# A change to a kernel

A Trainium2 kernel in raw Bass. Each change is traced through the code before it is run; then its result is given, and at the end why.

## The inputs

From the reference program:

~~~python
D_MODEL = 1024
BATCH = 1
SEQ = 256
DEPTH = 1
MEM_LEN = 256
ATT_HEADS = 8
ATT_HEAD_DIM = 64
ATT_WIDTH = ATT_HEADS * ATT_HEAD_DIM
MOBA_BLOCK = 256
MOBA_TOPK = 3
QUERY_CHUNK = 32
REL_BUCKETS = 32
REL_MAX_DIST = 128
CONV_WIDTH = D_MODEL // 2
CONV_K = 3
XATT_HEADS = 4
XATT_HEAD_DIM = 128
XATT_WIDTH = XATT_HEADS * XATT_HEAD_DIM
N_BRANCH = 3
N_EXPERTS = 32
TOP_K = 4
D_EXPERT = D_MODEL
SWIGLU_LIMIT = 7.0
SWIGLU_ALPHA = 1.702
ROUTE_BLOCK = 128
EPS = 1e-5
NEG = -1e30
IN_COLS = 3 * ATT_WIDTH + 3 * CONV_WIDTH + XATT_WIDTH + N_BRANCH * D_MODEL
kernel_name = "hybrid_moba_shortconv_xattn_moe"
_drawn_inputs = setup_inputs
def setup_inputs(seed: int = 0) -> dict:
    key = jax.random.key(seed)
    ks = jax.random.split(key, 24)
    f32 = jnp.float32
    L = DEPTH
    def nrm(k, shape, fan_in):
        return jax.random.normal(k, shape, f32) * (fan_in ** -0.5)
    def gain(k, shape):
        return 1.0 + 0.05 * jax.random.normal(k, shape, f32)
    return {
        "x": jax.random.normal(ks[0], (BATCH, SEQ, D_MODEL), f32),
        "mem": jax.random.normal(ks[1], (BATCH, MEM_LEN, D_MODEL), f32),
        "rel_bias": 0.3 * jax.random.normal(ks[2], (REL_BUCKETS, ATT_HEADS), f32),
        "norm_mix_g": gain(ks[3], (L, D_MODEL)),
        "w_in": nrm(ks[4], (L, D_MODEL, IN_COLS), D_MODEL),
        "b_gate": 0.1 * jax.random.normal(ks[5], (L, N_BRANCH, D_MODEL), f32),
        "conv_w": nrm(ks[6], (L, CONV_K, CONV_WIDTH), CONV_K),
        "norm_mem_g": gain(ks[7], (L, D_MODEL)),
        "w_mem_kv": nrm(ks[8], (L, D_MODEL, 2 * XATT_WIDTH), D_MODEL),
        "w_br_att": nrm(ks[9], (L, ATT_WIDTH, D_MODEL), ATT_WIDTH),
        "w_br_conv": nrm(ks[10], (L, CONV_WIDTH, D_MODEL), CONV_WIDTH),
        "w_br_xatt": nrm(ks[11], (L, XATT_WIDTH, D_MODEL), XATT_WIDTH),
        "w_out": nrm(ks[12], (L, D_MODEL, D_MODEL), D_MODEL),
        "norm_ffn_g": gain(ks[13], (L, D_MODEL)),
        "w_router": nrm(ks[14], (L, D_MODEL, N_EXPERTS), D_MODEL),
        "b_router": 0.01 * jax.random.normal(ks[15], (L, N_EXPERTS), f32),
        "w_gu": nrm(ks[16], (L, N_EXPERTS, D_MODEL, 2 * D_EXPERT), D_MODEL),
        "b_gu": 0.01 * jax.random.normal(ks[17], (L, N_EXPERTS, 2 * D_EXPERT), f32),
        "w_down": nrm(ks[18], (L, N_EXPERTS, D_EXPERT, D_MODEL), D_EXPERT),
        "b_down": 0.01 * jax.random.normal(ks[19], (L, N_EXPERTS, D_MODEL), f32),
        "norm_final_g": gain(ks[20], (D_MODEL,)),
    }
def setup_inputs(seed=0):
    import zlib
    import numpy as np
    out = dict(_drawn_inputs(seed))
    spreads = {}
    factors = {'norm_mem_g': 3.748, 'b_router': 3.136, 'b_gu': 8.0, 'b_down': 8.0}
    for name, (base, spread) in spreads.items():
        noise = np.random.default_rng([zlib.crc32(name.encode()), seed]).standard_normal(out[name].shape)
        drawn = base * np.exp(spread * noise) if base else spread * noise
        out[name] = __import__('jax').numpy.asarray(drawn.astype(out[name].dtype))
    for name, factor in factors.items():
        out[name] = (out[name] * factor).astype(out[name].dtype)
    return out
~~~

## The kernel

This version passes the check below. Parts that the changes do not touch are left out, as marked.

~~~python
import concourse.bass as bass
from concourse import mybir
import numpy as np
import math
from contextlib import ExitStack
P = 128
D = 1024
S = 256
M = 256
ATT_H, ATT_D = 8, 64
X_H, X_D = 4, 128
CONV = 512
E = 32
TOPK = 4
BUCKETS = 32
MAX_DIST = 128
EPS = 1e-5
NEG = -1e30
LIMIT = 7.0
ALPHA = 1.702
F = D
KC = D // P
TT = S // P
SLOTS = 64
PASSES = S // SLOTS
STEPS = PASSES * E
TOEP = 3 * P - 1
RING = 16
PIECE = 2048
DRING = 4
QA, KA, VA, CB, CC, CU, QX, GL = 0, 512, 1024, 1536, 2048, 2560, 3072, 3584
PROJ = ([("w_in", QA), ("w_in", QA + 256), ("w_in", KA), ("w_in", KA + 256),
# ... lines 33 to 36 left out
BRANCHES = [(1, "w_br_conv"), (0, "w_br_att"), (2, "w_br_xatt")]
GROUPS = [(b, w, half) for b, w in BRANCHES for half in range(2)]
N_PROJ = len(PROJ)
N_MIX = N_PROJ + 3 * len(GROUPS) + 4
HEADS = ATT_H + X_H
def shape_constants():
    c = np.zeros((P, 4 * P + STEPS + 1), np.float32)
    c[:, 0:P] = np.eye(P)
    c[:, P:2 * P] = np.triu(np.ones((P, P)), 1)
    c[:, 2 * P:3 * P] = np.tile(np.arange(SLOTS), 2)[None]
    for s in range(STEPS + 1):
        c[s % E, 3 * P + s] = 1.0
        c[E + s % E, 3 * P + s] = 1.0
    c[:, 3 * P + STEPS + 1:] = np.eye(P)[::-1]
    hot = np.zeros((BUCKETS + 1, TOEP), np.float32)
    exact = BUCKETS // 2
    for i in range(TOEP):
        dist = 2 * P - 1 - i
        if dist < 0:
            hot[BUCKETS, i] = 1.0
        elif dist < exact:
            hot[dist, i] = 1.0
        else:
            large = exact + int(math.log(dist / exact) / math.log(MAX_DIST / exact) * (BUCKETS - exact))
            hot[min(large, BUCKETS - 1), i] = 1.0
    return c, hot
def trunk_layer(nc, a, out, scratch):
    ctx = ExitStack()
    with ctx:
        build(nc, a, out, scratch, ctx)
def build(nc, a, out, scratch, ctx):
    fp32 = mybir.dt.float32
    i32 = mybir.dt.int32
    u32 = mybir.dt.uint32
    ALU = mybir.AluOpType
    ACT = mybir.ActivationFunctionType
    AX = mybir.AxisListType
    def sb(name, shape, dt=fp32):
        return nc.alloc_sbuf_tensor(name, shape, dt)
    ring = sb("ring", [P, RING, PIECE])
    dring = sb("dring", [P, DRING, PIECE])
    region_x = sb("region_x", [P, 2048])
    region_h = sb("region_h", [P, 2048])
    region_r = sb("region_r", [P, 6152])
    consts = sb("consts", [P, 3 * P + STEPS + 1])
    ones = sb("ones", [P, P])
    cols = sb("cols", [P, 60])
    stats = sb("stats", [P, 3, HEADS, 2])
    norm = sb("norm", [P, 4, 8])
    more_i32 = sb("more_i32", [1, 1], i32)
    best_u = sb("best_u", [P, TT, 8], u32)
    ident = consts[:, 0:P]
    before = consts[:, P:2 * P]
    slot_no = consts[:, 2 * P:3 * P]
    pick = consts[0:2 * E, 3 * P:]
    g_mix, g_mem, g_ffn = cols[:, 0:8], cols[:, 8:16], cols[:, 16:24]
    b_gate = cols[:, 24:48]
    conv_w = cols[:, 48:60]
# ... lines 95 to 100 left out
    x_nat = region_x[:, :].rearrange("p (t d) -> p t d", t=TT)
# ... lines 102 to 109 left out
    bias = region_r[:, 0:2048].rearrange("p (h k) -> p h k", h=ATT_H)
# ... lines 111 to 114 left out
    flip = region_r[:, 3072:3072 + P]
    sig = region_r[:, 5128:5640]
    prod = region_r[:, 5640:6152]
    rows = region_r[0:60, 5128:5256]
    table = region_r[0:BUCKETS + 1, 5256:5264]
    hot = region_r[0:BUCKETS + 1, 5264:5264 + TOEP]
    bias_of_dist = region_r[0:ATT_H, 5650:5650 + TOEP]
    squares2 = region_r[:, 2048:4096].rearrange("p (t d) -> p t d", t=TT)
    b_gu = region_r[0:2 * E, 0:1024]
    b_down = region_r[0:E, 1024:2048]
    y_sb = region_r[:, 1024:1536]
    hidT = region_r[:, 1536:2048]
    xg = region_r[:, 2048:2560].rearrange("p (c s) -> p c s", c=KC)
    g_sb = region_r[:, 2560:3072]
    sg = region_r[:, 3072:3584]
# ... lines 130 to 132 left out
    wexp = region_r[:, 4354:4354 + 2 * (STEPS + 1)].rearrange("p (t s) -> p t s", t=TT)
    gat = region_r[:, 4612:4612 + TT * SLOTS].rearrange("p (t s) -> p t s", t=TT)
    sca = region_r[:, 4740:4740 + TT * P].rearrange("p (t s) -> p t s", t=TT)
    scaT = region_r[:, 4996:4996 + TT * P].rearrange("p (t s) -> p t s", t=TT)
    sel = region_r[0:2 * E, 5252:5252 + SLOTS]
    logit = region_r[:, 5316:5380].rearrange("p (t e) -> p t e", t=TT)
    mask = region_r[:, 5380:5444].rearrange("p (t e) -> p t e", t=TT)
    hit = region_r[:, 5444:5476]
# ... lines 141 to 149 left out
    bank = [nc.alloc_psum_tensor(f"bank{n}", [P, 512], fp32) for n in range(8)]
    acc = [bank[0:2], bank[2:4]]
    gate_ps, lin_ps, tr_ps, y_ps = bank[4], bank[5], bank[6], bank[7]
    def sem(name):
        return ctx.enter_context(nc.semaphore(name))
    x_in = [sem(f"x_in{t}") for t in range(TT)]
    mem_in = [sem(f"mem_in{t}") for t in range(TT)]
    const_in, rows_in, bias_in, scratch_out = sem("const_in"), sem("rows_in"), sem("bias_in"), sem("scratch_out")
    x_again_in, expert_bias_in, router_in = sem("x_again_in"), sem("expert_bias_in"), sem("router_in")
    final_gain_in, out_done = sem("final_gain_in"), sem("out_done")
    piece_in = [sem(f"piece_in{n}") for n in range(RING)]
    down_in = [sem(f"down_in{n}") for n in range(DRING)]
    pieces_used, downs_used = sem("pieces_used"), sem("downs_used")
# ... lines 163 to 165 left out
    h2T_done, logits_done, rank_done = sem("h2T_done"), sem("logits_done"), sem("rank_done")
    wexpT_done, acc_open, acc_done = sem("wexpT_done"), sem("acc_open"), sem("acc_done")
    gathered, scaT_done, hidT_done, scattered = sem("gathered"), sem("scaT_done"), sem("hidT_done"), sem("scattered")
    table_set, cols_sb, dist_sb, mean_done, normed = sem("table_set"), sem("cols_sb"), sem("dist_sb"), sem("mean_done"), sem("normed")
    bias_sb = sem("bias_sb")
    hT_sb, proj_sb, att_scores_read, top_ready = sem("hT_sb"), sem("proj_sb"), sem("att_scores_read"), sem("top_ready")
    probs_ready, merged_sb, x2_sb, h2_sb, h2T_sb = sem("probs_ready"), sem("merged_sb"), sem("x2_sb"), sem("h2_sb"), sem("h2T_sb")
    best_ready, mask_sb, weights_sb, wexpT_sb = sem("best_ready"), sem("mask_sb"), sem("weights_sb"), sem("wexpT_sb")
    passes_ready = sem("passes_ready")
    gat_ready, sca_ready, sel_ready, xg_sb = sem("gat_ready"), sem("sca_ready"), sem("sel_ready"), sem("xg_sb")
    g_ready, up_read, hid_half, hid_ready = sem("g_ready"), sem("up_read"), sem("hid_half"), sem("hid_ready")
    sum_ready, fin_sb, dve_step = sem("sum_ready"), sem("fin_sb"), sem("dve_step")
    sq_done, root_done, exp_done, probsT_sb = sem("sq_done"), sem("root_done"), sem("exp_done"), sem("probsT_sb")
    y_att_sb, gates_sb, router_exp = sem("y_att_sb"), sem("gates_sb"), sem("router_exp")
    sig_ready, scaT_sb, hidT_sb, y_ready = sem("sig_ready"), sem("scaT_sb"), sem("hidT_sb"), sem("y_ready")
    block = ctx.enter_context(nc.Block())
    @block.sync
    def _(sp):
        def mixer_piece(p, src, chunks):
            if p >= RING:
                sp.wait_ge(pieces_used, p - RING + 1)
            dst = ring[:, p % RING, :].rearrange("p (c n) -> p c n", c=chunks)
            sp.dma_start(dst, src).then_inc(piece_in[p % RING], 16)
        for t in range(TT):
            sp.dma_start(x_nat[:, t, :], a["x"][0, t * P:(t + 1) * P, :]).then_inc(x_in[t], 16)
        p = 0
        for name, col in PROJ:
            if p == 4:
                for t in range(TT):
                    sp.dma_start(mem_nat[:, t, :], a["mem"][0, t * P:(t + 1) * P, :]).then_inc(mem_in[t], 16)
            mixer_piece(p, a[name][0, :, col:col + 256].rearrange("(c p) n -> p c n", p=P), KC)
            p += 1
        for b, name, half in GROUPS:
# ... lines 199 to 209 left out
        def expert_up(expert, slot0, uses):
            for c in range(KC):
                sp.wait_ge(pieces_used, uses + c)
                sp.dma_start(ring[:, slot0 + c, :],
                             a["w_gu"][0, bass.ds(expert, 1), c * P:(c + 1) * P, :].rearrange("e p n -> (e p) n"))\
                  .then_inc(piece_in[slot0 + c], 16)
        def expert_down(expert, uses):
            for j in range(DRING):
                if uses is not None:
                    sp.wait_ge(downs_used, uses + j)
                sp.dma_start(dring[:, j, :].rearrange("p (c n) -> p c n", c=2),
                             a["w_down"][0, bass.ds(expert, 1), j * 256:(j + 1) * 256, :]
                             .rearrange("e (c p) n -> p (e c) n", p=P)).then_inc(down_in[j], 16)
# ... lines 223 to 241 left out
        for t in range(TT):
            sp.wait_ge(fin_sb, t + 1)
            sp.dma_start(out[0, t * P:(t + 1) * P, :], x2[:, t, :]).then_inc(out_done, 16)
        sp.wait_ge(out_done, 16 * TT)
    @block.gpsimd
    def _(pool):
        pool.wait_ge(dist_sb, 1)
        pool.dma_start(scratch[:, 0:TOEP], bias_of_dist).then_inc(scratch_out, 16)
        pool.wait_ge(scratch_out, 16)
        for h in range(ATT_H):
            pool.dma_start(bias[:, h, :], bass.AP(scratch.tensor, h * 384, [[1, P], [1, 2 * P]]))\
                .then_inc(bias_in, 16)
        pool.wait_ge(att_scores_read, ATT_H)
        for half in range(2):
            pool.dma_start(b_gu[half * E:(half + 1) * E, :], a["b_gu"][0, :, half * F:(half + 1) * F])\
                .then_inc(expert_bias_in, 16)
        pool.dma_start(b_down, a["b_down"][0]).then_inc(expert_bias_in, 16)
        pool.wait_ge(merged_sb, 2 * len(GROUPS))
        pool.dma_start(w_rt, a["w_router"][0].rearrange("(c p) e -> p c e", p=P)).then_inc(router_in, 16)
        pool.dma_start(b_rt, a["b_router"].broadcast_to([P, E])).then_inc(router_in, 16)
    @block.scalar
    def _(act):
        act.dma_start(consts[:, :], a["consts"][:, 0:3 * P + STEPS + 1]).then_inc(const_in, 16)
        act.dma_start(flip, a["consts"][:, 3 * P + STEPS + 1:]).then_inc(rows_in, 16)
        for k, name in enumerate(("norm_mix_g", "norm_mem_g", "norm_ffn_g")):
            act.dma_start(rows[8 * k:8 * k + 8, :], a[name].rearrange("o (r c) -> (o r) c", c=P)).then_inc(rows_in, 16)
        act.dma_start(rows[24:48, :], a["b_gate"][0].rearrange("b (r c) -> (b r) c", c=P)).then_inc(rows_in, 16)
        act.dma_start(rows[48:60, :], a["conv_w"][0].rearrange("b (r c) -> (b r) c", c=P)).then_inc(rows_in, 16)
        act.dma_start(table[0:BUCKETS, :], a["rel_bias"]).then_inc(rows_in, 16)
        act.dma_start(hot, a["hot"]).then_inc(rows_in, 16)
        def square_sums(src, into, n, t):
            act.activation(into[:, t, :], src[:, t, :], ACT.Square, accum_out=norm[:, n, t:t + 1]).then_inc(sq_done, 1)
        def root(n):
            act.wait_ge(mean_done, n + 1)
            act.activation(norm[:, n, 4:6], norm[:, n, 2:4], ACT.Sqrt).then_inc(root_done, 1)
        for n, (src, loaded) in enumerate(((x_nat, x_in), (mem_nat, mem_in))):
            for t in range(TT):
# ... lines 279 to 298 left out
        def probsT_copy(hh):
            act.wait_ge(probsT_done, hh + 1)
            n = 384 if hh < ATT_H else 512
            act.activation(probsT[hh % 2][:, 0:n], bank[4][:, 0:n], ACT.Copy).then_inc(probsT_sb, 1)
        def pv_copy(hh):
            if hh < ATT_H and hh % 2 == 0:
                return
            u, dst = (hh // 2, qk[:, hh // 2, :]) if hh < ATT_H else (hh - ATT_H // 2, qx[:, hh - ATT_H, :])
            act.wait_ge(pv_done, u + 1)
            act.activation(dst, bank[5][:, (u % 2) * 256:(u % 2) * 256 + 256], ACT.Copy).then_inc(y_att_sb, 1)
        def heads(j, lo, hi):
            if lo <= j < hi:
                exp(j)
            if lo <= j - 2 < hi:
                probsT_copy(j - 2)
            if lo <= j - 3 < hi:
                pv_copy(j - 3)
# ... lines 316 to 341 left out
        with act.Fori(0, more * (E // 2) + E // 2) as i:
            for u in range(2):
                s = i * 2 + u
                act.wait_ge(g_ready, s + 1)
                act.activation(sg, g_sb, ACT.Sigmoid, scale=ALPHA).then_inc(sig_ready, 1)
                act.wait_ge(scaT_done, s + 1)
                act.wait_ge(scattered, s + 1)
                act.activation(scaT.rearrange("p t s -> p (t s)"), y_ps[:, 0:TT * P], ACT.Copy).then_inc(scaT_sb, 1)
                act.wait_ge(hidT_done, s + 1)
                act.activation(hidT, tr_ps[:, :], ACT.Copy).then_inc(hidT_sb, 1)
                act.wait_ge(downs_used, (s + 1) * DRING)
                act.activation(y_sb, y_ps[:, :], ACT.Copy).then_inc(y_ready, 1)
        for t in range(TT):
            act.wait_ge(sum_ready, t + 1)
            square_sums(x2, h2, 3, t)
            act.wait_ge(mean_done, 4 + t)
            act.activation(norm[:, 3, 4 + t:5 + t], norm[:, 3, 2 + t:3 + t], ACT.Sqrt).then_inc(root_done, 1)
    @block.vector
    def _(dve):
        steps = [0]
        def link(ins):
            steps[0] += 1
            ins.then_inc(dve_step, 1)
            dve.wait_ge(dve_step, steps[0])
        dve.memset(ones[:, :], 1.0)
        dve.memset(z[:, :, 0:2], 0.0)
        dve.memset(table[BUCKETS:BUCKETS + 1, :], NEG).then_inc(table_set, 1)
        def rstd(n):
            dve.wait_ge(sq_done, TT * (n + 1))
            dve.tensor_scalar(norm[:, n, 2:4], norm[:, n, 0:2], 1.0 / D, EPS, ALU.mult, ALU.add).then_inc(mean_done, 1)
            dve.wait_ge(root_done, n + 1)
            link(dve.reciprocal(norm[:, n, 6:8], norm[:, n, 4:6]))
        def normalise(n, src, dst, done):
            for t in range(TT):
                dve.tensor_scalar(dst[:, t, :], src[:, t, :], norm[:, n, 6 + t:7 + t], None, ALU.mult).then_inc(done, 1)
        def with_gain(ps, gain, dst, half, t, done):
            g4 = gain[:, 4 * half:4 * half + 4].unsqueeze(2).broadcast_to([P, 4, P])
            dve.tensor_tensor(dst[:, 4 * half:4 * half + 4, t * P:(t + 1) * P],
                              ps[:, :].rearrange("p (c t) -> p c t", c=4), g4, ALU.mult).then_inc(done, 1)
# ... lines 381 to 390 left out
        def projection(u):
            dve.wait_ge(pieces_used, u + 1)
            ps = bank[u % 2][:, :].rearrange("p (k t) -> p k t", k=2)
            name, col = PROJ[u]
            if name == "w_mem_kv":
                j = col // 256
                ins = (dve.tensor_copy(kx[:, 2 * j:2 * j + 2, :], ps) if j < 2 else
                       dve.tensor_copy(vx[:, :, (j - 2) * 256:(j - 1) * 256], ps))
            elif col < VA:
                ins = dve.tensor_copy(qk[:, col // P:col // P + 2, :], ps)
            elif col < CB:
                ins = dve.tensor_copy(v_att[:, :, col - VA:col - VA + 256], ps)
            elif col >= QX:
                ins = dve.tensor_copy(qx[:, (col - QX) // P:(col - QX) // P + 2, :], ps)
            elif col >= CU:
                k = (col - CU) // P
                dve.wait_ge(proj_sb, u - 1)
                ins = dve.tensor_tensor(z[:, k:k + 2, 2:], ps, z[:, k:k + 2, 2:], ALU.mult)
            elif col >= CC:
                k = (col - CC) // P
                ins = dve.tensor_copy(z[:, k:k + 2, 2:], ps)
            else:
                k = (col - CB) // P
                ins = dve.tensor_tensor(y_conv[:, k:k + 2, :], ps, y_conv[:, k:k + 2, :], ALU.mult)
            ins.then_inc(proj_sb, 1)
            if name == "w_in" and CU <= col < QX:
                dve.wait_ge(proj_sb, u + 1)
                for c in range(k, k + 2):
                    link(dve.tensor_scalar(y_conv[:, c, :], z[:, c, 0:S], conv_w[:, c:c + 1], None, ALU.mult))
                    for tap in (1, 2):
                        w = conv_w[:, 4 * tap + c:4 * tap + c + 1]
                        link(dve.scalar_tensor_tensor(y_conv[:, c, :], z[:, c, tap:tap + S], w, y_conv[:, c, :],
                                                      ALU.mult, ALU.add))
# ... lines 424 to 442 left out
        def head_norm(hh):
            dve.wait_ge(exp_done, hh + 1)
            link(dve.reciprocal(top[:, hh, :], sums[:, hh, :]))
            pr = probs[hh % 2]
            cuts = (slice(0, 256), slice(256, 384 if hh < ATT_H else 512))
            for n, cut in enumerate(cuts):
                last = dve.tensor_scalar(pr[:, cut], pr[:, cut], top[:, hh, n:n + 1], None, ALU.mult)
            last.then_inc(probs_ready, 1)
        def heads(j, lo, hi):
            if lo <= j < hi:
                head_top(j)
            if lo <= j - 1 < hi:
                head_norm(j - 1)
# ... lines 456 to 529 left out
        last = dve.memset(place[:, :, STEPS:], -1.0)
# ... lines 531 to 544 left out
        def gather_matrix(s):
            for t in range(TT):
                last = dve.tensor_scalar(gat[:, t, :], slot_no[:, 0:SLOTS], place[:, t, bass.ds(s, 1)], None, ALU.is_equal)
            last.then_inc(gat_ready, 1)
        def scatter_matrix(s):
            for t in range(TT):
                last = dve.tensor_scalar(sca[:, t, :], slot_no, place[:, t, bass.ds(s, 1)], wexp[:, t, bass.ds(s, 1)],
                                         ALU.is_equal, ALU.mult)
            last.then_inc(sca_ready, 1)
        def bias_selector(s):
            dve.tensor_copy(sel, pick[:, bass.ds(s, 1)].broadcast_to([2 * E, SLOTS])).then_inc(sel_ready, 1)
        gather_matrix(0)
        scatter_matrix(0)
        bias_selector(0)
        dve.wait_ge(acc_open, 1)
        dve.memset(scaT, 0.0).then_inc(scaT_sb, 1)
        dve.memset(y_sb, 0.0).then_inc(y_ready, 1)
        dve.memset(hidT[:, 0:2], 0.0).then_inc(hidT_sb, 1)
        dve.memset(g_sb[:, 0:2], 0.0).then_inc(up_read, 1)
        dve.wait_ge(gathered, 1)
        dve.tensor_tensor(xg, tr_ps[:, :].rearrange("p (c s) -> p c s", c=KC),
                          g_ffn.unsqueeze(2).broadcast_to([P, KC, SLOTS]), ALU.mult).then_inc(xg_sb, 1)
        more = dve.value_load(more_i32[0:1, 0:1], min_val=0, max_val=PASSES - 1)
        with dve.Fori(0, more * (E // 2) + E // 2) as i:
            for u in range(2):
# ... lines 570 to 573 left out
                dve.tensor_scalar(g_sb, gate_ps[:, :], LIMIT, None, ALU.min).then_inc(g_ready, 1)
                dve.tensor_scalar(hid, lin_ps[:, :], LIMIT, -LIMIT, ALU.min, ALU.max).then_inc(up_read, 1)
                dve.wait_ge(g_ready, s + 1)
                dve.wait_ge(up_read, s + 2)
                dve.scalar_tensor_tensor(hid, hid, 1.0, g_sb, ALU.add, ALU.mult).then_inc(hid_half, 1)
                dve.wait_ge(hid_half, s + 1)
                dve.wait_ge(sig_ready, s + 1)
                dve.tensor_tensor(hid, hid, sg, ALU.mult).then_inc(hid_ready, 1)
                bias_selector(s + 1)
                dve.wait_ge(gathered, s + 2)
                dve.tensor_tensor(xg, tr_ps[:, :].rearrange("p (c s) -> p c s", c=KC),
                                  g_ffn.unsqueeze(2).broadcast_to([P, KC, SLOTS]), ALU.mult).then_inc(xg_sb, 1)
                dve.wait_ge(scaT_done, s + 1)
                scatter_matrix(s + 1)
        dve.wait_ge(acc_done, 1)
        dve.wait_ge(final_gain_in, 16)
        for t in range(TT):
            for half in range(2):
# ... lines 592 to 603 left out
    def _(pe):
        mm, transpose = pe.matmul, pe.transpose
        def loaded(p):
            pe.wait_ge(piece_in[p % RING], 16 * (p // RING + 1))
            return ring[:, p % RING, :]
        def transposed(src, u, out_bank, done):
            t, half = u // 2, u % 2
            for c in range(4):
                last = transpose(out_bank[:, c * P:(c + 1) * P], src[:, t, (4 * half + c) * P:(4 * half + c + 1) * P], ident)
            last.then_inc(done, 1)
        pe.wait_ge(rows_in, 16 * 8)
        pe.wait_ge(const_in, 16)
        pe.wait_ge(table_set, 1)
        transpose(bank[2][:, 0:60], rows, ident[0:60, 0:60]).then_inc(cols_done, 1)
        mm(bank[3][0:ATT_H, 0:TOEP], table, hot, start=True, stop=True).then_inc(dist_done, 1)
        for u in range(4):
            pe.wait_ge(normed, u // 2 + 1)
            transposed(x_nat, u, bank[4 + u], hT_done)
        def projection(u):
            if u >= 2:
                pe.wait_ge(proj_sb, u - 1)
            w = loaded(u).rearrange("p (c n) -> p c n", c=KC)
            name, col = PROJ[u]
            src = hT if name == "w_in" else memT
            values = VA <= col < CB if name == "w_in" else col >= 512
            for k in range(2):
                dst, cut = bank[u % 2][:, k * 256:k * 256 + 256], slice(k * P, k * P + P)
                for c in range(KC):
                    lhsT, rhs = (src[:, c, cut], w[:, c, :]) if values else (w[:, c, cut], src[:, c, :])
                    last = mm(dst, lhsT, rhs, start=(c == 0), stop=(c == KC - 1))
            last.then_inc(pieces_used, 1)
# ... lines 635 to 654 left out
        def probs_transposed(hh):
            pe.wait_ge(probs_ready, hh + 1)
            if hh:
                pe.wait_ge(probsT_sb, hh)
            pr, dst = probs[hh % 2], bank[4]
            moves = ([(0, 256), (128, 0), (256, 128)] if hh < ATT_H else
                     [(k * 256 + t * P, t * 256 + k * P) for k in range(2) for t in range(TT)])
            for to, at in moves:
                last = transpose(dst[:, to:to + P], pr[:, at:at + P], ident)
            last.then_inc(probsT_done, 1)
# ... lines 665 to 682 left out
        def heads(j, lo, hi):
            if lo <= j < hi:
                scores(j)
            if lo <= j - 2 < hi:
                probs_transposed(j - 2)
            if lo <= j - 3 < hi:
                values(j - 3)
        pe.wait_ge(hT_sb, 4)
        for u in range(4):
            projection(u)
        pe.wait_ge(bias_in, 16 * ATT_H)
        pe.wait_ge(cols_sb, 1)
        pe.wait_ge(dist_sb, 1)
        for j in range(4):
            if j >= 2:
                pe.wait_ge(bias_sb, j - 1)
            mm(bank[2 + j % 2][:, :], flip, bias[:, 2 * j:2 * j + 2, :].rearrange("p h k -> p (h k)"),
               start=True, stop=True).then_inc(bias_flipped, 1)
        for u in range(4):
            pe.wait_ge(normed, TT + u // 2 + 1)
# ... lines 703 to 709 left out
        def gate_logits(n):
            g = n // 2
            w = loaded(N_PROJ + 3 * g + n % 2).rearrange("p (c n) -> p c n", c=KC)
            if n < 2:
                pe.wait_ge(proj_sb, N_PROJ - 1 + n)
            else:
                pe.wait_ge(gates_sb, n - 1)
            for k in range(2):
                for c in range(KC):
                    last = mm(bank[n % 2][:, k * 256:k * 256 + 256], w[:, c, k * P:(k + 1) * P], hT[:, c, :],
                              start=(c == 0), stop=(c == KC - 1))
            last.then_inc(pieces_used, 1)
# ... lines 722 to 769 left out
        mm(bank[5][:, 2 * E:3 * E], ones[:, :], mask[:, 0, :], start=True, stop=False)
        mm(bank[5][:, 2 * E:3 * E], ones[:, :], mask[:, 1, :], start=False, stop=True).then_inc(rank_done, 1)
        pe.wait_ge(weights_sb, 1)
        for t in range(TT):
            last = mm(bank[6][0:E, t * P:(t + 1) * P], wexp[:, t, 0:E], ident, start=True, stop=True)
        last.then_inc(wexpT_done, 1)
        pe.wait_ge(wexpT_sb, 1)
        pe.wait_ge(expert_bias_in, 16 * 3)
        for t in range(TT):
            for half in range(2):
                last = mm(acc[t][half][:, :], wexpT[:, t * P:(t + 1) * P], b_down[:, half * 512:half * 512 + 512],
                          start=True, stop=False)
        last.then_inc(acc_open, 1)
        def gather(s):
            pe.wait_ge(gat_ready, s + 1)
            for c in range(KC):
                for t in range(TT):
                    last = mm(tr_ps[:, c * SLOTS:(c + 1) * SLOTS], h2[:, t, c * P:(c + 1) * P], gat[:, t, :],
                              start=(t == 0), stop=(t == TT - 1))
            last.then_inc(gathered, 1)
        def scatter(stop):
            for t in range(TT):
                for half in range(2):
                    last = mm(acc[t][half][:, :], scaT[64 * half:64 * half + 64, t, :], y_sb[64 * half:64 * half + 64, :],
                              start=False, stop=stop)
            return last
        gather(0)
        more = pe.value_load(more_i32[0:1, 0:1], min_val=0, max_val=PASSES - 1)
        with pe.Fori(0, more * (E // 2) + E // 2) as i:
            for u in range(2):
                s = i * 2 + u
                slot0 = 8 if u == 0 else 0
                uses = i * 16 + 16 * ((N_MIX + 8 * u) // RING + 1)
                pe.wait_ge(sel_ready, s + 1)
                pe.wait_ge(up_read, s + 1)
                for half in range(2):
                    for k, ps in enumerate((gate_ps, lin_ps)):
                        mm(ps[64 * half:64 * half + 64, :], sel[E * k:E * (k + 1), :],
                           b_gu[E * k:E * (k + 1), half * 512:half * 512 + 512], start=True, stop=False)
                pe.wait_ge(xg_sb, s + 1)
                for c in range(KC):
                    pe.wait_ge(piece_in[slot0 + c], uses)
# ... lines 812 to 830 left out
                last.then_inc(hidT_done, 1)
                pe.wait_ge(hidT_sb, s + 2)
                pe.wait_ge(scaT_sb, s + 2)
                for c in range(KC):
                    if c % 2 == 0:
                        pe.wait_ge(down_in[c // 2], (s + 1) * 16)
                    lhsT = hidT[:, (c % 4) * P + 64 * (c // 4):(c % 4) * P + 64 * (c // 4) + 64]
# ... lines 838 to 846 left out
_INS = ["x", "mem", "rel_bias", "norm_mix_g", "w_in", "b_gate", "conv_w", "norm_mem_g", "w_mem_kv",
        "w_br_att", "w_br_conv", "w_br_xatt", "w_out", "norm_ffn_g", "w_router", "b_router",
        "w_gu", "b_gu", "w_down", "b_down", "norm_final_g"]
def kernel(**inputs):
# ... lines 851 to 853 left out
    from concourse.bass_utils import run_bass_kernel_spmd as _run
    nc = _bacc.Bacc("TRN2", target_bir_lowering=False, num_devices=1)
    given = {name: _np.ascontiguousarray(inputs[name]) for name in _INS}
    given["consts"], given["hot"] = shape_constants()
    arrays, args = {}, {}
    for name, value in given.items():
        arrays[f"in_{name}_dram"] = value
        args[name] = nc.dram_tensor(f"in_{name}_dram", value.shape, _mybir.dt.from_np(value.dtype), kind="ExternalInput").ap()
    out = nc.dram_tensor("out_0_dram", (1, S, D), _mybir.dt.float32, kind="ExternalOutput").ap()
    scratch = nc.dram_tensor("bias_scratch", [ATT_H, 384], _mybir.dt.float32, kind="Internal").ap()
# ... lines 864 to 867 left out
~~~

## The check

Each version is built for the chip and then run in the instruction-level simulator with its race detector on. The run must end, and the outputs must be finite and agree with the reference within bounds. A version can fail by a data race, a semaphore race, a deadlock, NaN or inf, wrong values, a read of memory that it has not written, or a refusal by the build. The simulator fills memory that was never written with NaN and refuses most reads of bytes that still belong to an earlier tile. The race detector takes semaphore waits and drains, with what follows from them, as order. Queue order serves between TensorE's matmuls and transposes, except in the row-tile case below; on another engine it does not order a compute instruction's write after an earlier compute instruction's read, whatever the distance. It also counts as data races, when nothing orders them, two engines on one PSUM bank and 32-partition quadrant, reads included; two matmuls from different row tiles of one tiling mode into one bank and quadrant; and two Pool instructions in which different Q7 cores both read or both write the same 16 partitions, the cores being counted from each operand's start partition. A wait on an engine's compute instruction covers its earlier compute instructions. Most reads of SBUF or PSUM bytes last written under another tensor's name are refused, padding included.

## Change 1, to the kernel above

~~~diff
--- before.py
+++ after.py
@@ -39,15 +39,17 @@
 N_PROJ = len(PROJ)
 N_MIX = N_PROJ + 3 * len(GROUPS) + 4
 HEADS = ATT_H + X_H
+C_ID, C_TRI, C_SLOT, C_HALF, C_PICK = 0, P, 2 * P, 3 * P, 4 * P
+C_KEPT = C_PICK + STEPS + 1
 def shape_constants():
-    c = np.zeros((P, 4 * P + STEPS + 1), np.float32)
-    c[:, 0:P] = np.eye(P)
-    c[:, P:2 * P] = np.triu(np.ones((P, P)), 1)
-    c[:, 2 * P:3 * P] = np.tile(np.arange(SLOTS), 2)[None]
-    for s in range(STEPS + 1):
-        c[s % E, 3 * P + s] = 1.0
-        c[E + s % E, 3 * P + s] = 1.0
-    c[:, 3 * P + STEPS + 1:] = np.eye(P)[::-1]
+    c = np.zeros((P, C_KEPT + P), np.float32)
+    r = np.arange(P)
+    c[:, C_ID:C_ID + P] = np.eye(P)
+    c[:, C_TRI:C_TRI + P] = np.triu(np.ones((P, P)), 1)
+    c[:, C_SLOT:C_SLOT + P] = np.tile(np.arange(SLOTS), 2)[None]
+    c[:, C_HALF:C_HALF + P] = (r[:, None] % (2 * E) // E) == (r[None] // SLOTS)
+    c[:, C_PICK:C_KEPT] = (r[:, None] % E) == (np.arange(STEPS + 1)[None] % E)
+    c[:, C_KEPT:] = np.eye(P)[::-1]
     hot = np.zeros((BUCKETS + 1, TOEP), np.float32)
     exact = BUCKETS // 2
     for i in range(TOEP):
@@ -66,6 +68,7 @@
         build(nc, a, out, scratch, ctx)
 def build(nc, a, out, scratch, ctx):
     fp32 = mybir.dt.float32
+    fp32r = mybir.dt.float32r
     i32 = mybir.dt.int32
     u32 = mybir.dt.uint32
     ALU = mybir.AluOpType
@@ -78,17 +81,26 @@
     region_x = sb("region_x", [P, 2048])
     region_h = sb("region_h", [P, 2048])
     region_r = sb("region_r", [P, 6152])
-    consts = sb("consts", [P, 3 * P + STEPS + 1])
+    r_at = nc.sbuf_base - 4 * 6152
+    def in_region_r(name, shape, at):
+        return nc.alloc_sbuf_tensor_at(name, shape, fp32r, offset=r_at + 4 * at)
+    scaT = in_region_r("scaT", [P, TT, P], 5000)
+    sel = in_region_r("sel", [P, P], 5256)
+    b_parts = in_region_r("b_parts", [P, 1024], 0)
+    y_parts = sb("y_parts", [P, 1024], fp32r)
+    consts = sb("consts", [P, C_KEPT])
     ones = sb("ones", [P, P])
     cols = sb("cols", [P, 60])
+    zero = sb("zero", [P, 2])
     stats = sb("stats", [P, 3, HEADS, 2])
     norm = sb("norm", [P, 4, 8])
     more_i32 = sb("more_i32", [1, 1], i32)
     best_u = sb("best_u", [P, TT, 8], u32)
-    ident = consts[:, 0:P]
-    before = consts[:, P:2 * P]
-    slot_no = consts[:, 2 * P:3 * P]
-    pick = consts[0:2 * E, 3 * P:]
+    ident = consts[:, C_ID:C_ID + P]
+    before = consts[:, C_TRI:C_TRI + P]
+    slot_no = consts[:, C_SLOT:C_SLOT + P]
+    half_of = consts[:, C_HALF:C_HALF + P]
+    pick = consts[:, C_PICK:C_KEPT]
     g_mix, g_mem, g_ffn = cols[:, 0:8], cols[:, 8:16], cols[:, 16:24]
     b_gate = cols[:, 24:48]
     conv_w = cols[:, 48:60]
@@ -116,14 +128,13 @@
     sig = region_r[:, 5128:5640]
     prod = region_r[:, 5640:6152]
     rows = region_r[0:60, 5128:5256]
-    table = region_r[0:BUCKETS + 1, 5256:5264]
-    hot = region_r[0:BUCKETS + 1, 5264:5264 + TOEP]
+    table_hot = region_r[0:BUCKETS + 1, 5256:5264 + TOEP]
+    table, hot = table_hot[:, 0:ATT_H], table_hot[:, ATT_H:]
     bias_of_dist = region_r[0:ATT_H, 5650:5650 + TOEP]
     squares2 = region_r[:, 2048:4096].rearrange("p (t d) -> p t d", t=TT)
-    b_gu = region_r[0:2 * E, 0:1024]
+    b_gu = region_r[:, 0:1024]
     b_down = region_r[0:E, 1024:2048]
-    y_sb = region_r[:, 1024:1536]
-    hidT = region_r[:, 1536:2048]
+    hidT = region_r[:, 1024:1536]
     xg = region_r[:, 2048:2560].rearrange("p (c s) -> p c s", c=KC)
     g_sb = region_r[:, 2560:3072]
     sg = region_r[:, 3072:3584]
@@ -133,8 +144,8 @@
     wexp = region_r[:, 4354:4354 + 2 * (STEPS + 1)].rearrange("p (t s) -> p t s", t=TT)
     gat = region_r[:, 4612:4612 + TT * SLOTS].rearrange("p (t s) -> p t s", t=TT)
     sca = region_r[:, 4740:4740 + TT * P].rearrange("p (t s) -> p t s", t=TT)
-    scaT = region_r[:, 4996:4996 + TT * P].rearrange("p (t s) -> p t s", t=TT)
-    sel = region_r[0:2 * E, 5252:5252 + SLOTS]
+    w_slot = region_r[:, 6132:6133]
+    unused = region_r[:, 1536:1536 + TT * P]
     logit = region_r[:, 5316:5380].rearrange("p (t e) -> p t e", t=TT)
     mask = region_r[:, 5380:5444].rearrange("p (t e) -> p t e", t=TT)
     hit = region_r[:, 5444:5476]
@@ -154,7 +165,7 @@
         return ctx.enter_context(nc.semaphore(name))
     x_in = [sem(f"x_in{t}") for t in range(TT)]
     mem_in = [sem(f"mem_in{t}") for t in range(TT)]
-    const_in, rows_in, bias_in, scratch_out = sem("const_in"), sem("rows_in"), sem("bias_in"), sem("scratch_out")
+    rows_in, bias_in, scratch_out = sem("rows_in"), sem("bias_in"), sem("scratch_out")
     x_again_in, expert_bias_in, router_in = sem("x_again_in"), sem("expert_bias_in"), sem("router_in")
     final_gain_in, out_done = sem("final_gain_in"), sem("out_done")
     piece_in = [sem(f"piece_in{n}") for n in range(RING)]
@@ -166,7 +177,7 @@
     h2T_done, logits_done, rank_done = sem("h2T_done"), sem("logits_done"), sem("rank_done")
     wexpT_done, acc_open, acc_done = sem("wexpT_done"), sem("acc_open"), sem("acc_done")
     gathered, scaT_done, hidT_done, scattered = sem("gathered"), sem("scaT_done"), sem("hidT_done"), sem("scattered")
-    table_set, cols_sb, dist_sb, mean_done, normed = sem("table_set"), sem("cols_sb"), sem("dist_sb"), sem("mean_done"), sem("normed")
+    cols_sb, dist_sb, mean_done, normed = sem("cols_sb"), sem("dist_sb"), sem("mean_done"), sem("normed")
     bias_sb = sem("bias_sb")
     hT_sb, proj_sb, att_scores_read, top_ready = sem("hT_sb"), sem("proj_sb"), sem("att_scores_read"), sem("top_ready")
     probs_ready, merged_sb, x2_sb, h2_sb, h2T_sb = sem("probs_ready"), sem("merged_sb"), sem("x2_sb"), sem("h2_sb"), sem("h2T_sb")
@@ -174,10 +185,11 @@
     passes_ready = sem("passes_ready")
     gat_ready, sca_ready, sel_ready, xg_sb = sem("gat_ready"), sem("sca_ready"), sem("sel_ready"), sem("xg_sb")
     g_ready, up_read, hid_half, hid_ready = sem("g_ready"), sem("up_read"), sem("hid_half"), sem("hid_ready")
+    b_parts_ready, scaT_sb, y_ready = sem("b_parts_ready"), sem("scaT_sb"), sem("y_ready")
     sum_ready, fin_sb, dve_step = sem("sum_ready"), sem("fin_sb"), sem("dve_step")
     sq_done, root_done, exp_done, probsT_sb = sem("sq_done"), sem("root_done"), sem("exp_done"), sem("probsT_sb")
     y_att_sb, gates_sb, router_exp = sem("y_att_sb"), sem("gates_sb"), sem("router_exp")
-    sig_ready, scaT_sb, hidT_sb, y_ready = sem("sig_ready"), sem("scaT_sb"), sem("hidT_sb"), sem("y_ready")
+    sig_ready, hidT_sb, w_slot_ready, y_high = sem("sig_ready"), sem("hidT_sb"), sem("w_slot_ready"), sem("y_high")
     block = ctx.enter_context(nc.Block())
     @block.sync
     def _(sp):
@@ -186,8 +198,12 @@
                 sp.wait_ge(pieces_used, p - RING + 1)
             dst = ring[:, p % RING, :].rearrange("p (c n) -> p c n", c=chunks)
             sp.dma_start(dst, src).then_inc(piece_in[p % RING], 16)
-        for t in range(TT):
-            sp.dma_start(x_nat[:, t, :], a["x"][0, t * P:(t + 1) * P, :]).then_inc(x_in[t], 16)
+        sp.dma_start(x_nat[:, 0, :], a["x"][0, 0:P, :]).then_inc(x_in[0], 16)
+        sp.dma_start(x_nat[:, 1, :], a["x"][0, P:2 * P, :]).then_inc(x_in[1], 16)
+        sp.dma_start(rows, a["rows"]).then_inc(rows_in, 16)
+        sp.dma_start(consts[:, :], a["consts"][:, 0:C_KEPT]).then_inc(rows_in, 16)
+        sp.dma_start(table_hot, a["table_hot"]).then_inc(rows_in, 16)
+        sp.dma_start(flip, a["consts"][:, C_KEPT:]).then_inc(rows_in, 16)
         p = 0
         for name, col in PROJ:
             if p == 4:
@@ -248,12 +264,12 @@
         pool.wait_ge(dist_sb, 1)
         pool.dma_start(scratch[:, 0:TOEP], bias_of_dist).then_inc(scratch_out, 16)
         pool.wait_ge(scratch_out, 16)
-        for h in range(ATT_H):
-            pool.dma_start(bias[:, h, :], bass.AP(scratch.tensor, h * 384, [[1, P], [1, 2 * P]]))\
-                .then_inc(bias_in, 16)
+        pool.dma_start(bias, bass.AP(scratch.tensor, 0, [[1, P], [384, ATT_H], [1, 2 * P]])).then_inc(bias_in, 16)
         pool.wait_ge(att_scores_read, ATT_H)
-        for half in range(2):
-            pool.dma_start(b_gu[half * E:(half + 1) * E, :], a["b_gu"][0, :, half * F:(half + 1) * F])\
+        for q in range(4):
+            half = q % 2
+            pool.dma_start(b_gu[q * E:(q + 1) * E, :].rearrange("e (k n) -> e k n", k=2),
+                           a["b_gu"][0].rearrange("e (k h n) -> e k h n", k=2, h=2)[:, :, half, :])\
                 .then_inc(expert_bias_in, 16)
         pool.dma_start(b_down, a["b_down"][0]).then_inc(expert_bias_in, 16)
         pool.wait_ge(merged_sb, 2 * len(GROUPS))
@@ -261,18 +277,12 @@
         pool.dma_start(b_rt, a["b_router"].broadcast_to([P, E])).then_inc(router_in, 16)
     @block.scalar
     def _(act):
-        act.dma_start(consts[:, :], a["consts"][:, 0:3 * P + STEPS + 1]).then_inc(const_in, 16)
-        act.dma_start(flip, a["consts"][:, 3 * P + STEPS + 1:]).then_inc(rows_in, 16)
-        for k, name in enumerate(("norm_mix_g", "norm_mem_g", "norm_ffn_g")):
-            act.dma_start(rows[8 * k:8 * k + 8, :], a[name].rearrange("o (r c) -> (o r) c", c=P)).then_inc(rows_in, 16)
-        act.dma_start(rows[24:48, :], a["b_gate"][0].rearrange("b (r c) -> (b r) c", c=P)).then_inc(rows_in, 16)
-        act.dma_start(rows[48:60, :], a["conv_w"][0].rearrange("b (r c) -> (b r) c", c=P)).then_inc(rows_in, 16)
-        act.dma_start(table[0:BUCKETS, :], a["rel_bias"]).then_inc(rows_in, 16)
-        act.dma_start(hot, a["hot"]).then_inc(rows_in, 16)
+        act.wait_ge(mean_done, 1)
+        act.activation(norm[:, 0, 4:6], norm[:, 0, 2:4], ACT.Sqrt)
         def square_sums(src, into, n, t):
             act.activation(into[:, t, :], src[:, t, :], ACT.Square, accum_out=norm[:, n, t:t + 1]).then_inc(sq_done, 1)
         def root(n):
-            act.wait_ge(mean_done, n + 1)
+            act.wait_ge(mean_done, n + 2)
             act.activation(norm[:, n, 4:6], norm[:, n, 2:4], ACT.Sqrt).then_inc(root_done, 1)
         for n, (src, loaded) in enumerate(((x_nat, x_in), (mem_nat, mem_in))):
             for t in range(TT):
@@ -345,16 +355,19 @@
                 act.wait_ge(g_ready, s + 1)
                 act.activation(sg, g_sb, ACT.Sigmoid, scale=ALPHA).then_inc(sig_ready, 1)
                 act.wait_ge(scaT_done, s + 1)
-                act.wait_ge(scattered, s + 1)
-                act.activation(scaT.rearrange("p t s -> p (t s)"), y_ps[:, 0:TT * P], ACT.Copy).then_inc(scaT_sb, 1)
+                act.wait_ge(y_ready, s + 1)
+                act.activation(unused, y_ps[:, 0:TT * P], ACT.Copy, accum_out=w_slot).then_inc(w_slot_ready, 1)
                 act.wait_ge(hidT_done, s + 1)
                 act.activation(hidT, tr_ps[:, :], ACT.Copy).then_inc(hidT_sb, 1)
                 act.wait_ge(downs_used, (s + 1) * DRING)
-                act.activation(y_sb, y_ps[:, :], ACT.Copy).then_inc(y_ready, 1)
+                act.wait_ge(w_slot_ready, s + 1)
+                act.activation(y_parts[0:64, 0:512], y_ps[0:64, :], ACT.Copy, scale=w_slot[0:64, :])
+                act.activation(y_parts[64:128, 512:1024], y_ps[64:128, :], ACT.Copy, scale=w_slot[64:128, :])\
+                    .then_inc(y_high, 1)
         for t in range(TT):
             act.wait_ge(sum_ready, t + 1)
             square_sums(x2, h2, 3, t)
-            act.wait_ge(mean_done, 4 + t)
+            act.wait_ge(mean_done, 5 + t)
             act.activation(norm[:, 3, 4 + t:5 + t], norm[:, 3, 2 + t:3 + t], ACT.Sqrt).then_inc(root_done, 1)
     @block.vector
     def _(dve):
@@ -363,9 +376,9 @@
             steps[0] += 1
             ins.then_inc(dve_step, 1)
             dve.wait_ge(dve_step, steps[0])
+        dve.memset(norm[:, 0, 2:4], 1.0).then_inc(mean_done, 1)
         dve.memset(ones[:, :], 1.0)
         dve.memset(z[:, :, 0:2], 0.0)
-        dve.memset(table[BUCKETS:BUCKETS + 1, :], NEG).then_inc(table_set, 1)
         def rstd(n):
             dve.wait_ge(sq_done, TT * (n + 1))
             dve.tensor_scalar(norm[:, n, 2:4], norm[:, n, 0:2], 1.0 / D, EPS, ALU.mult, ALU.add).then_inc(mean_done, 1)
@@ -552,13 +565,20 @@
                                          ALU.is_equal, ALU.mult)
             last.then_inc(sca_ready, 1)
         def bias_selector(s):
-            dve.tensor_copy(sel, pick[:, bass.ds(s, 1)].broadcast_to([2 * E, SLOTS])).then_inc(sel_ready, 1)
+            dve.tensor_scalar(sel[:, :], half_of, pick[:, bass.ds(s, 1)], None, ALU.mult).then_inc(sel_ready, 1)
         gather_matrix(0)
         scatter_matrix(0)
         bias_selector(0)
         dve.wait_ge(acc_open, 1)
-        dve.memset(scaT, 0.0).then_inc(scaT_sb, 1)
-        dve.memset(y_sb, 0.0).then_inc(y_ready, 1)
+        dve.wait_ge(expert_bias_in, 16 * 5)
+        dve.tensor_copy(b_parts[0:64, :], b_gu[0:64, :])
+        link(dve.tensor_copy(y_parts[64:128, :], b_gu[64:128, :]))
+        dve.tensor_tensor(b_parts[64:128, :], b_gu[64:128, :], y_parts[64:128, :].bitcast(fp32), ALU.subtract)\
+            .then_inc(b_parts_ready, 1)
+        dve.wait_ge(b_parts_ready, 1)
+        link(dve.memset(zero[:, :], 0.0))
+        dve.tensor_copy(scaT[:, :, :].rearrange("p t s -> p (t s)"), zero[:, 0:1].broadcast_to([P, TT * P])).then_inc(scaT_sb, 1)
+        dve.tensor_copy(y_parts[:, :], zero[:, 0:1].broadcast_to([P, 1024])).then_inc(y_ready, 1)
         dve.memset(hidT[:, 0:2], 0.0).then_inc(hidT_sb, 1)
         dve.memset(g_sb[:, 0:2], 0.0).then_inc(up_read, 1)
         dve.wait_ge(gathered, 1)
@@ -579,12 +599,22 @@
                 dve.wait_ge(hid_half, s + 1)
                 dve.wait_ge(sig_ready, s + 1)
                 dve.tensor_tensor(hid, hid, sg, ALU.mult).then_inc(hid_ready, 1)
+                dve.wait_ge(scaT_done, s + 1)
+                dve.wait_ge(scattered, s + 1)
+                dve.tensor_scalar(scaT[:, :, :].rearrange("p t s -> p (t s)"), y_ps[:, 0:TT * P], 0.0, None, ALU.not_equal)\
+                    .then_inc(scaT_sb, 1)
                 bias_selector(s + 1)
                 dve.wait_ge(gathered, s + 2)
                 dve.tensor_tensor(xg, tr_ps[:, :].rearrange("p (c s) -> p c s", c=KC),
                                   g_ffn.unsqueeze(2).broadcast_to([P, KC, SLOTS]), ALU.mult).then_inc(xg_sb, 1)
-                dve.wait_ge(scaT_done, s + 1)
                 scatter_matrix(s + 1)
+                dve.wait_ge(downs_used, (s + 1) * DRING)
+                dve.wait_ge(y_high, s + 1)
+                dve.scalar_tensor_tensor(y_parts[64:128, 0:512], y_ps[0:64, :], w_slot[0:64, :],
+                                         y_parts[0:64, 0:512].bitcast(fp32), ALU.mult, ALU.subtract)
+                dve.scalar_tensor_tensor(y_parts[0:64, 512:1024], y_ps[64:128, :], w_slot[64:128, :],
+                                         y_parts[64:128, 512:1024].bitcast(fp32), ALU.mult, ALU.subtract)\
+                    .then_inc(y_ready, 1)
         dve.wait_ge(acc_done, 1)
         dve.wait_ge(final_gain_in, 16)
         for t in range(TT):
@@ -611,9 +641,7 @@
             for c in range(4):
                 last = transpose(out_bank[:, c * P:(c + 1) * P], src[:, t, (4 * half + c) * P:(4 * half + c + 1) * P], ident)
             last.then_inc(done, 1)
-        pe.wait_ge(rows_in, 16 * 8)
-        pe.wait_ge(const_in, 16)
-        pe.wait_ge(table_set, 1)
+        pe.wait_ge(rows_in, 16 * 4)
         transpose(bank[2][:, 0:60], rows, ident[0:60, 0:60]).then_inc(cols_done, 1)
         mm(bank[3][0:ATT_H, 0:TOEP], table, hot, start=True, stop=True).then_inc(dist_done, 1)
         for u in range(4):
@@ -690,7 +718,7 @@
         pe.wait_ge(hT_sb, 4)
         for u in range(4):
             projection(u)
-        pe.wait_ge(bias_in, 16 * ATT_H)
+        pe.wait_ge(bias_in, 16)
         pe.wait_ge(cols_sb, 1)
         pe.wait_ge(dist_sb, 1)
         for j in range(4):
@@ -774,7 +802,7 @@
             last = mm(bank[6][0:E, t * P:(t + 1) * P], wexp[:, t, 0:E], ident, start=True, stop=True)
         last.then_inc(wexpT_done, 1)
         pe.wait_ge(wexpT_sb, 1)
-        pe.wait_ge(expert_bias_in, 16 * 3)
+        pe.wait_ge(expert_bias_in, 16 * 5)
         for t in range(TT):
             for half in range(2):
                 last = mm(acc[t][half][:, :], wexpT[:, t * P:(t + 1) * P], b_down[:, half * 512:half * 512 + 512],
@@ -790,10 +818,11 @@
         def scatter(stop):
             for t in range(TT):
                 for half in range(2):
-                    last = mm(acc[t][half][:, :], scaT[64 * half:64 * half + 64, t, :], y_sb[64 * half:64 * half + 64, :],
+                    last = mm(acc[t][half][:, :], scaT[:, t, :], y_parts[:, half * 512:half * 512 + 512],
                               start=False, stop=stop)
             return last
         gather(0)
+        pe.wait_ge(b_parts_ready, 1)
         more = pe.value_load(more_i32[0:1, 0:1], min_val=0, max_val=PASSES - 1)
         with pe.Fori(0, more * (E // 2) + E // 2) as i:
             for u in range(2):
@@ -802,10 +831,8 @@
                 uses = i * 16 + 16 * ((N_MIX + 8 * u) // RING + 1)
                 pe.wait_ge(sel_ready, s + 1)
                 pe.wait_ge(up_read, s + 1)
-                for half in range(2):
-                    for k, ps in enumerate((gate_ps, lin_ps)):
-                        mm(ps[64 * half:64 * half + 64, :], sel[E * k:E * (k + 1), :],
-                           b_gu[E * k:E * (k + 1), half * 512:half * 512 + 512], start=True, stop=False)
+                for k, ps in enumerate((gate_ps, lin_ps)):
+                    mm(ps[:, :], sel[:, :], b_parts[:, k * 512:k * 512 + 512], start=True, stop=False)
                 pe.wait_ge(xg_sb, s + 1)
                 for c in range(KC):
                     pe.wait_ge(piece_in[slot0 + c], uses)
@@ -831,6 +858,7 @@
                 last.then_inc(hidT_done, 1)
                 pe.wait_ge(hidT_sb, s + 2)
                 pe.wait_ge(scaT_sb, s + 2)
+                pe.wait_ge(w_slot_ready, s + 1)
                 for c in range(KC):
                     if c % 2 == 0:
                         pe.wait_ge(down_in[c // 2], (s + 1) * 16)
@@ -854,7 +882,11 @@
     from concourse.bass_utils import run_bass_kernel_spmd as _run
     nc = _bacc.Bacc("TRN2", target_bir_lowering=False, num_devices=1)
     given = {name: _np.ascontiguousarray(inputs[name]) for name in _INS}
-    given["consts"], given["hot"] = shape_constants()
+    given["consts"], hot = shape_constants()
+    given["rows"] = _np.concatenate([given.pop(k).reshape(-1, P) for k in
+                                     ("norm_mix_g", "norm_mem_g", "norm_ffn_g", "b_gate", "conv_w")])
+    future = _np.full((1, ATT_H), NEG, _np.float32)
+    given["table_hot"] = _np.concatenate([_np.concatenate([given.pop("rel_bias"), future]), hot], axis=1)
     arrays, args = {}, {}
     for name, value in given.items():
         arrays[f"in_{name}_dram"] = value
~~~

### Trace

1. Hunks in order.
- Constants gain `half_of`; `pick` covers 128 partitions.
- fp32r tensors `scaT` (word 5000), `sel` (5256) and `b_parts` (0) alias `region_r`; `y_parts` and `zero` are new.
- `table_hot` merged; `b_gu` on 128 partitions; `hidT` at 1024; `w_slot` at 6132; `unused` at 1536.
- `const_in` and `table_set` removed; `b_parts_ready`, `w_slot_ready`, `y_high` added.
- SP issues four `rows_in` DMAs.
- Pool: one `bias` DMA, four `b_gu` DMAs.
- ACT: DMAs removed, an early Sqrt into `norm[:, 0, 4:6]`, `mean_done` waits raised by 1.
- ACT loop: `y_ps` (bank 7) summed into `w_slot`, scaled copies into `y_parts`.
- DVE: memset on `norm[:, 0, 2:4]`, new `sel`, `b_parts` split, `scaT` from `y_ps`, residuals into `y_parts`.
- PE: waits changed on `rows_in`, `bias_in`, `expert_bias_in`; K=128 bias and scatter matmuls; waits on `b_parts_ready`, `w_slot_ready`.
- Host builds `rows` and `table_hot`.

2. `rows_in`. PE waits `16 * 4`, and SP prints four increments. The old kernel printed 1+3+1+1+1+1 = 8 and waited `16 * 8`, so no unseen increment exists and 64 is the full count. `rows` has 8+8+8+24+12 = 60 rows; `table_hot` is 33 × (8+383) = 391 columns, equal to 5264+383−5256. Row 32 holds NEG, replacing the memset. Closed by the counts.

3. `mean_done`. The memset gives 1, `rstd(0)` gives 2, and `root(0)` waits 0+2. After `rstd(2)` the value is 4; the final trips give 5 and 6, matching `5 + t`. Every increment comes from DVE.

4. The early Sqrt. After `act.wait_ge(mean_done, 1)` it reads `norm[:, 0, 2:4]` and writes `norm[:, 0, 4:6]`, with no increment. Does the write of `norm[:, 0, 2:4]` in `rstd(0)` race with that read? It stands behind `dve.wait_ge(sq_done, 2)`, raised by later ACT Squares, and a wait on an engine's compute instruction covers its earlier compute instructions. `root(0)` rewrites 4:6 after `mean_done` 2, which follows `sq_done` 2, so the second write is ordered too.

5. Pool DMAs. The bias source `[[1, P], [384, 8], [1, 256]]` reaches 7·384+127+255 = 3070, column 382 of head 7, inside the written `0:TOEP`. `bias_in` has one increment and a wait of 16. `expert_bias_in` receives 4+1 DMAs, 80, as both waits ask. Rows q·32.. hold half q%2 as [gate 512 | lin 512]; partitions 64:128 repeat 0:64.

6. `b_parts`. The copy onto `b_parts[0:64]` reads `b_gu[0:64]`, written under `region_r`, in place. The subtract reads `b_gu[64:128]` and `y_parts[64:128]`, both starting at partition 64, after the `link`. PE reads `b_parts` behind `b_parts_ready`, which covers the earlier copy. `sel[r, m]` is 1 where r%32 is the expert and (r%64)//32 = m//64, so the output sums row r (high part) and row r+64 (remainder). `y_parts` is zeroed only after `dve.wait_ge(b_parts_ready, 1)`, which closes the write after read.

7. Names and bytes. `scaT` spans 5000:5256, clear of `sca` (4740:4996). `sel` spans 5256:5384 and now overlaps `logit` (5316:5380) and `mask[:, 0, 0:4]` (5380:5384); the old `sel` ended at 5316. `bias_selector(0)` runs before `dve.wait_ge(acc_open, 1)`. PE's last printed reads of `mask` raise `rank_done`; the DVE waits and router reads before `bias_selector(0)` lie in lines 456 to 544, left out, as does the layout around `w_slot` (141 to 149). Not decided here. `r_at` depends on the meaning of `nc.sbuf_base`, about which the Trainium skill does not say. Growth is about 4.6 KiB per partition; the total is not formed here.

8. Bank 7, first use in a trip. `y_ps[:, 0:256]` holds the transposed `sca` after `scaT_done` reaches s+1. Two readers now exist.
ACT: `wait_ge(scaT_done, s + 1)`, `wait_ge(y_ready, s + 1)`, then `activation(unused, y_ps[:, 0:TT * P], ... accum_out=w_slot)`, incrementing `w_slot_ready`.
DVE: `wait_ge(scaT_done, s + 1)`, `wait_ge(scattered, s + 1)`, then `tensor_scalar(scaT..., y_ps[:, 0:TT * P], 0.0, None, ALU.not_equal)`, incrementing `scaT_sb`.
Both cover all 128 partitions of bank 7.

9. Is DVE's read ordered after ACT's? Trip s=0: the DVE waits printed before it are `g_ready` 1, `up_read` 2, `hid_half` 1, `sig_ready` 1, `scaT_done` 1, `scattered` 1. The only ACT semaphore is `sig_ready`, raised by the Sigmoid that precedes the sum. `w_slot_ready` is waited on by ACT itself and by PE before the down matmuls, never by DVE in a printed line. Could `scattered` carry it? Its value 1 comes from the first `scatter` of zeroed `scaT` and `y_parts`; PE's `wait_ge(scaT_sb, s + 2)` and the new `w_slot_ready` wait come later, before the down matmuls. The call itself is in lines left out, but the old ACT waited on `scattered` s+1 before raising `scaT_sb` to s+2, so it lies before that PE wait. It carries nothing from the sum. Lines 570 to 573 precede the `g_ready` increment, which the sum follows through ACT's `g_ready` wait, so they cannot wait on it either.

10. Is ACT's read ordered after DVE's? ACT waits `g_ready` 1, `scaT_done` 1 and `y_ready` 1. `y_ready` 1 is the prologue zero copy; at s=5 the value 6 comes from the residual that ends trip 4; at the last trip likewise from the previous one. `g_ready` s+1 is raised before the `not_equal` read. `scaT_done` s+1 precedes the `not_equal` read by DVE's own wait. Neither direction has an edge. The Trainium skill, "PSUM — Partial Sum Buffer", states that a ScalarE read and a VectorE read on one bank and quadrant collide, and the check counts that pair as a data race. The fault stands in every trip from s=0.

11. Bank 7, second use. Down matmuls wait `scaT_sb` s+2 and `w_slot_ready` s+1, after both readers. ACT's scaled copies wait `downs_used` and `w_slot_ready`; DVE's residuals wait `y_high` s+1, so these reads are serial. ACT's writes of `y_parts` follow `downs_used`, later on PE than the scatter reading it. The next `w_slot` write waits `y_ready`, after DVE's use of it.

12. Operands. In the first residual, `w_slot[0:64]` and `y_parts[0:64, 0:512]` start at partition 0; in the second both start at 64. One tensor input comes from PSUM, the allowed maximum. Whether fp32r outputs and a 64-channel write at another start partition are accepted, the Trainium skill does not say; a refusal is possible but not shown.

13. Values. Scatter half 0 sums rows 0:64 (high) and 64:128 (remainder) of columns 0:512; `slot_no` repeats 64 slots, so `scaT` is the same on both halves. The weight moves into `w_slot`. The algebra matches the old product.

14. Weighing. A build refusal (steps 7, 12) would come first but rests on unknown builder behaviour; the `sel` overlap rests on unseen lines. The unordered ACT and DVE reads of bank 7 follow from printed lines and do not depend on schedule. The forecast is a data race on `y_ps` in trip 0.

Verdict before the run: it fails with a data race (chance of passing: 5 in 100).

### Result

The version failed with a data race.

~~~text
PsumBankConflict: PSUM bank conflict (core 0): DVE READ(bank7) and the earlier Activation READ(bank7) both use PSUM bank 7, partitions 0-31, and nothing orders them: the earlier instruction is Activation instruction #82 and engine DVE is only synchronized with Activation instructions through #81.
Prior Instruction I-714 : ACT Activation wait:S[y_ready]>=R[Activation_tmp_708] out=[dt.float32@region_r_set+1536:[[6152, 128], [1, 256]], dt.float32@region_r_set+6132:[[6152, 128], [1, 1]]] in=[dt.float32@bank7_set:[[512, 128], [1, 256]], 0, 1, 0] func=ActivationFunctionType.Copy  update:S[w_slot_ready]++1
Current Instruction I-1223 : DVE TensorScalarPtr wait:S[scattered]>=R[DVE_tmp_1189] out=[dt.float32r@scaT_49_set:[[256, 128], [1, 256]]] in=[dt.float32@bank7_set:[[512, 128], [1, 256]], 0] op0=AluOpType.not_equal reverse0=False op1=AluOpType.bypass reverse1=False apply_transpose=False is_tensor_scalar_addr=False is_scalar_tensor_tensor=False is_tensor_tensor_scan=False negate_second_output=False  update:S[scaT_sb]++1
~~~

## Trying a fix

Steps 8 to 10 found this fault. Instruction I-714 is ACT's sum raising `w_slot_ready`; I-1223 is DVE's `not_equal` read of bank 7. DVE is synchronized through Activation #81, the sum being #82. DVE must wait for the sum's own increment before reading.

~~~diff
--- before.py
+++ after.py
@@ -602,4 +602,5 @@
                 dve.wait_ge(scaT_done, s + 1)
                 dve.wait_ge(scattered, s + 1)
+                dve.wait_ge(w_slot_ready, s + 1)
                 dve.tensor_scalar(scaT[:, :, :].rearrange("p t s -> p (t s)"), y_ps[:, 0:TT * P], 0.0, None, ALU.not_equal)\
                     .then_inc(scaT_sb, 1)
~~~

The wait puts DVE's read after ACT's sum in every trip. The sum needs `scaT_done` s+1 and `y_ready` s+1, both available without this DVE read, so no cycle forms. The next `w_slot_ready` increment waits for `y_ready` s+2, which DVE raises after the new wait, so the count is safe. What remains open is the unseen layout around `w_slot` and values after trip 0; a pass is likely. Chance of passing: 83 in 100.

The patched version passed the check.

The run bears out that the missing edge between the two reads of bank 7 made the version fail, and that the added wait closes no cycle; the patched version was not run on a chip. The patch cures the fault and gives up the overlap of those two reads, which is the fault itself. `dve.wait_ge(scaT_done, s + 1)` is now implied by the new wait. An ACT wait for `scaT_sb` s+2 before its sum would order the two reads the other way; that was not run.

## Why change 1 failed

The rule comes from the check and from the Trainium skill, "PSUM — Partial Sum Buffer": two engines may not use one bank and quadrant at once, reads included. In the original kernel ScalarE was the only printed reader of the transposed `sca`, so the pair did not exist.

On a chip, overlapping reads would do harm: the same page reports a `PSUM_COLLISION` error and mostly wrong data for colliding readers.

The trace in hindsight. Steps 9 and 10 decided it, and they hold. Step 7's growth is slightly off: the printed shapes add 4096 + 512 + 8 = 4616 bytes per partition, about 4.5 KiB and not 4.6. Step 9 placed `scattered` by inference, because its increment is left out; the message bears that out. Step 7 left `r_at`, the space total and the overlap of `sel` with `logit` and `mask` open, and step 12 left the fp32r outputs and the shifted 64-partition writes open. The build accepted them, and the patched version keeps them all and passes, so none fails the check; their behaviour on a chip is not run.

To carry over. When a change adds a second engine that reads or writes a PSUM bank and quadrant in use, list the waits of both accesses and look for a chain that puts one after the other. The chain is a semaphore raised by one access, or by a later compute instruction or a drain of its engine, and awaited before the other, directly or through a third engine. A shared wait on the producing matmul orders each reader after the write but not against the other reader.
